# A change to a kernel

A Trainium2 kernel in raw Bass. Each change is traced through the code before it is run; then its result is given, and at the end why.

## The inputs

From the reference program:

~~~python
D_MODEL = 1024
BATCH = 1
SEQ = 1024
DEPTH = 1
DEC_BATCH = 8
DEC_SEQ = 16
PAST_LEN = 128
CHUNK = 64
N_META = 16
QBLOCK = 128
H_A = 4
DK_A = 32
DV_A = 64
GATE_RANK = 16
GATE_TAU = 16.0
H_B = 4
DH_B = 64
CONV_W = 4
H_C = 8
HKV_C = 2
DH_C = 64
H_IDX = 4
D_IDX = 32
TOPK_KEYS = 256
N_EXPERTS = 16
N_GROUPS = 4
TOPK_GROUPS = 1
TOP_K = 2
D_EXPERT = 256
W_A = H_A * DV_A
W_B = H_B * DH_B
W_C = H_C * DH_C
D_MIX = W_A + W_B + W_C
LN_EPS = 1e-5
ALPHA = (2 * DEPTH) ** 0.25
BETA = (8 * DEPTH) ** -0.25
_SPLITS = (
    ('a_q', H_A * DK_A), ('a_k', H_A * DK_A), ('a_v', W_A), ('a_g', GATE_RANK), ('a_r', W_A),
    ('b_qk', 2 * W_B), ('b_v', W_B), ('b_i', H_B), ('b_f', H_B), ('b_o', W_B),
    ('c_q', W_C), ('c_k', HKV_C * DH_C), ('c_v', HKV_C * DH_C),
    ('c_qi', H_IDX * D_IDX), ('c_w', H_IDX), ('c_ki', D_IDX),
)
D_IN = sum(n for _, n in _SPLITS)
kernel_name = 'hybrid_gla_mlstm_dsa_moe_stream_step'
~~~

The reference program's inputs, by name, type and shape:

~~~text
x_prompt: float32 [1, 1024, 1024]
x_sample: float32 [8, 16, 1024]
cache_k: float32 [1, 8, 128, 2, 64]
cache_v: float32 [1, 8, 128, 2, 64]
cache_kidx: float32 [1, 8, 128, 32]
state_gla: float32 [1, 8, 4, 32, 64]
state_mlstm_c: float32 [1, 8, 4, 64, 64]
state_mlstm_n: float32 [1, 8, 4, 64]
state_mlstm_m: float32 [1, 8, 4]
state_conv: float32 [1, 8, 3, 512]
meta_tokens: float32 [16, 1024]
ln_in_g: float32 [1024]
ln_in_b: float32 [1024]
w_in: float32 [1, 1024, 2748]
b_in: float32 [1, 2748]
w_gla_gate: float32 [1, 16, 128]
b_gla_gate: float32 [1, 128]
g_gla_norm: float32 [1, 256]
conv_w: float32 [1, 4, 512]
conv_b: float32 [1, 512]
b_forget: float32 [1, 4]
g_mlstm_norm: float32 [1, 256]
w_out: float32 [1, 1024, 1024]
ln1_g: float32 [1, 1024]
ln1_b: float32 [1, 1024]
w_router: float32 [1024, 16]
b_router: float32 [16]
w_gate: float32 [1, 16, 1024, 256]
w_up: float32 [1, 16, 1024, 256]
w_down: float32 [1, 16, 256, 1024]
ln2_g: float32 [1, 1024]
ln2_b: float32 [1, 1024]
~~~

## The kernel

This version passes the check below. Parts that the changes do not touch are left out, as marked.

~~~python
from contextlib import ExitStack
import concourse.bass as bass
import numpy as np
from concourse import mybir
F32 = mybir.dt.float32
I32 = mybir.dt.int32
U32 = mybir.dt.uint32
BF16 = mybir.dt.bfloat16
ALU = mybir.AluOpType
ACT = mybir.ActivationFunctionType
AX = mybir.AxisListType
ds = bass.ds
P = 128
D = 1024
KD = D // P
SEQ, NSEQ, SLEN, META = 1024, 8, 16, 16
NT = SEQ // P
SAMPLE = NT
MT = NT + 1
TOK = SEQ + NSEQ * SLEN
TT = TOK // P
ALL = TOK + META
PROMPT = META + SEQ
# ... lines 24 to 26 left out
HC, KVC, DHC = 8, 2, 64
HI, DI = 4, 32
# ... lines 29 to 35 left out
AV, AR, BV, BO, CV, CK, CI, CW = 0, 256, 512, 768, 1024, 1152, 1280, 1312
TM, TG = 1320, 440
F_QI, F_KI, F_AQ, F_AK, F_BQ, F_BK, F_CQ, F_CK, F_MISC = 0, 1, 2, 3, 4, 6, 8, 12, 13
FM = 14
# ... lines 40 to 49 left out
    def __init__(self, eng, sem, base=0):
        self.eng, self.sem, self.base, self.k = eng, sem, base, 0
    def link(self, ins):
        self.k += 1
        ins.then_inc(self.sem, 1)
        self.eng.wait_ge(self.sem, self.base + self.k)
# ... lines 56 to 69 left out
def cols(m, name):
    a, b = CONSTS[name]
    return m.const[:, a:b]
class Bump:
    def __init__(self, m, tag, start, end):
        self.m, self.tag, self.o, self.end = m, tag, start, end
    def __call__(self, name, shape, dtype=F32):
        n = int(np.prod(shape[1:])) * 4
        at = self.o
        self.o = at + (n + 31) // 32 * 32
        assert self.o <= self.end, (self.tag, name, self.o - self.end)
        return self.m.at(self.tag + name, shape, at, dtype)
def over(ap, shape):
    return ap.broadcast_to(shape)
def phase_norm_in(nc, m, d):
    with ExitStack() as ctx:
        sem = Semaphores(nc, "p1_")
        al = Bump(m, "p1_", m.FMO + F_AQ * ALL * 4, m.HTO)
        m.wtm, m.btm = al("wtm", [P, KD, TM]), al("btm", [P, TM])
        m.own_o = al.o
        al = Bump(m, "p1_", m.SCR, m.END)
        gb, x, h0 = al("gb", [P, 2, D]), al("x", [P, 3, D]), al("h0", [P, 3, D])
        stats, mv = al("stats", [P, 3, 2, 6]), al("mv", [P, 3, 4])
        pT = [ctx.enter_context(nc.psum_tensor(f"p1_T{i}", [P, 4, P], F32)) for i in range(4)]
        gb_in, consts_in, w_in = sem("gb_in"), sem("consts_in"), sem("w_in")
        x_in, h0_out = [sem(f"x_in{i}") for i in range(3)], [sem(f"h0_out{i}") for i in range(3)]
        dve_own, act_own, scaled = sem("dve_own"), sem("act_own"), sem("scaled")
        var_ready, rstd_ready, xn_ready, h0_ready = sem("var_ready"), sem("rstd_ready"), sem("xn_ready"), sem("h0_ready")
        turned, hT_copied = sem("turned"), sem("hT_copied")
        ctx.enter_context(sem)
        with nc.Block() as block:
# ... lines 101 to 173 left out
                def copy(r, u, rows=P):
                    t = 3 * r + u
                    dst = m.hT[:, :, ds(META + t * P, P)] if rows == P else m.hT[:, :, 0:META]
                    act.wait_ge(h0_ready, t + 1)
                    if rows == P:
                        act.dma_start(m.h0_dram[ds(t * P, P), :], h0[:, u, :]).then_inc(h0_out[u], 16)
                    for b in range(2):
                        act.wait_ge(turned, 2 * t + b + 1)
                        nc.scalar.copy(dst[:, 4 * b:4 * b + 4, :], pT[b][:, :, 0:rows]).then_inc(hT_copied, 1)
# ... lines 183 to 199 left out
            def _(pe):
                pe.wait_ge(consts_in, 16)
                def turn(r, u, rows=P):
                    t = 3 * r + u
                    pe.wait_ge(h0_ready, t + 1)
                    for b in range(2):
                        if not isinstance(r, int) or r or u:
                            pe.wait_ge(hT_copied, 2 * t - 1 + b)
                        for k in range(4):
                            mm = nc.tensor.transpose(pT[b][:, k, 0:rows], h0[0:rows, u, (4 * b + k) * P:(4 * b + k + 1) * P],
                                                     cols(m, "ident")[0:rows, 0:rows])
                        mm.then_inc(turned, 1)
# ... lines 212 to 217 left out
SK = 2 * P
NK = [META + P * (t + 1) for t in range(NT)] + [SK]
KEY_AT = [sum(NK[:t]) for t in range(TT + 1)]
LATE = (NT - 2, NT - 1)
EXTRA = 4
SCORE_AT = [sum(NK[s] for s in range(t) if (s in LATE) == (t in LATE)) for t in range(TT)] + [
    sum(NK[t] for t in range(TT) if t not in LATE) + EXTRA]
# ... lines 225 to 230 left out
def q_cols(t):
    return slice(META + P * t, META + P * t + P)
# ... lines 233 to 235 left out
def key_bias(nc, own, m, t, taken):
    N, at = NK[t], KEY_AT[t]
# ... lines 238 to 245 left out
def phase_project(nc, m, d):
    with ExitStack() as ctx:
        sem = Semaphores(nc, "p2_")
        m.bias = m.at("key_bias", [P, KEY_AT[TT]], m.END - TT * 1024 - BIAS_BYTES, BF16)
        al = Bump(m, "p2_", m.SCR, m.END - TT * 1024 - BIAS_BYTES)
        w, score = al("w", [P, 2, KD, P]), al("score", [P, SCORE_AT[TT]])
        hist, up, wc = al("hist", [P, 4, NSEQ, 3]), al("up", [P, NSEQ, SLEN + 3]), al("wc", [P, 4, 5])
        last_p, last_s = al("last_p", [P, 4, 3]), al("last_s", [P, 4, NSEQ, 3])
        both = Bump(m, "p2_", al.o, al.o + 8192)
        relu = al("relu", [P, 4, 512])
# ... lines 256 to 274 stand in the diff
            @block.sync
            def _(sp):
                for u in range(2):
                    sp.dma_start(w[:, u, :, :], d["w_fm"][u, :, :, :]).then_inc(w_in[u], 16)
                sp.dma_start(bfm[:, :], d["b_fm"]).then_inc(b_in, 16)
                sp.dma_start(kiC[:, :, :], d["kiT_cache"]).then_inc(kiC_in, 16)
                sp.dma_start(hist[:, :, :, :], d["conv_hist"]).then_inc(conv_in, 16)
                sp.dma_start(wc[:, :, :], d["conv_wb"]).then_inc(conv_in, 16)
                with sp.Fori(1, FM // 2) as r:
                    for u in range(2):
                        sp.wait_ge(fm_ready, 6 * r + (3 * u - 3))
# ... lines 286 to 290 left out
                sp.wait_ge(bias_added, len(groups))
                n = 0
                for name, c, width in (("k", CK, 128), ("v", CV, 128), ("kidx", CI, DI)):
                    out = d["p_" + name]
                    sp.dma_start(out[0:META, :], m.tm[0:META, MT, c:c + width]).then_inc(rows_out, 16)
                    sp.dma_start(out[META:PROMPT, :].rearrange("(j p) c -> p j c", p=P),
                                   m.tm[:, 0:NT, c:c + width]).then_inc(rows_out, 16)
                    sp.dma_start(d["s_" + name], m.tm[:, SAMPLE, c:c + width]).then_inc(rows_out, 16)
                    n += 3
                sp.wait_ge(rows_out, 16 * n)
            @block.gpsimd
            def _(pool):
# ... lines 303 to 315 left out
                for c in range(4):
# ... lines 317 to 331 left out
                    for j in range(1, 4):
# ... lines 333 to 336 left out
                        ins = g.tensor_tensor(accs, accs, parts, ALU.add)
                        if j < 3:
                            own.link(ins)
                    ins.then_inc(acc_ready, 1)
                for c in range(2):
                    pool.wait_ge(silu_ready, 3 + c)
# ... lines 343 to 353 stand in the diff
                        free(c)
                        for k in range(KD):
                            mm = nc.tensor.matmul(ps[3 * u + c][:, 0:b - a], w[:, u, k, :], m.hT[:, k, a:b],
# ... lines 357 to 365 stand in the diff
                        pe.wait_ge(qiz_ready, 1)
                    for a, b in key_spans(t):
# ... lines 368 to 374 stand in the diff
                                for i in range(NSEQ):
                                    nc.tensor.matmul(bank[:, 0:P], qiz[i_rows(h), i, :], kiC[i_rows(h), i, :],
                                                     start=i == 0, stop=i == NSEQ - 1)
                                mm = nc.tensor.matmul(bank[:, P:SK], m.fm[i_rows(h), F_QI, q_cols(t)],
# ... lines 379 to 395 stand in the diff
                    for u in range(2):
                        tile(r, u, lambda c: pe.wait_ge(fm_copied, 6 * r + (3 * u + c - 5)))
            @block.scalar
            def _(act):
                act.wait_ge(b_in, 16)
                def feature_tile(r, u):
                    for c, (a, b) in enumerate(spans):
                        act.wait_ge(fm_ready, 6 * r + (3 * u + c + 1))
                        nc.scalar.activation(m.fm[:, 2 * r + u, a:b], ps[3 * u + c][:, 0:b - a], ACT.Identity,
# ... lines 405 to 410 stand in the diff
                        for h in range(HI):
# ... lines 412 to 423 stand in the diff
                with act.Fori(1, F_BK // 2) as r:
                    for u in range(2):
# ... lines 426 to 430 left out
                    nc.scalar.activation(m.fm[:, F_BQ + c, :], acc[:, :], ACT.Silu).then_inc(silu_ready, 1)
# ... lines 432 to 441 stand in the diff
                        for h in range(HI):
                            n_raw += 1
# ... lines 444 to 452 stand in the diff
                    own.link(nc.vector.memset(score_of(m, score, t, NK[t] - 64, NK[t])[0:64], NEG))
                own.link(nc.vector.memset(score[:, SCORE_AT[NT] + SK:SCORE_AT[TT]], 3e38))
                new = score_of(m, score, NT, P, SK)
                own.link(nc.vector.tensor_tensor(new, new, cols(m, "otherseq"), ALU.add))
                for t in range(TT):
# ... lines 458 to 463 left out
                    src = score_of(m, score, t, 0, N if t < NT else N + EXTRA)
                    def a_round(k):
                        nc.vector.max(top[:, :], src).then_inc(round_own, 1)
                        dve.wait_ge(round_own, 2 * k + 1)
                        nc.vector.match_replace(src, top[:, :], src, TAKEN).then_inc(round_own, 1)
# ... lines 469 to 481 left out
    own.link(nc.scalar.activation(out, out, ACT.Exp, scale=-1.0))
    return nc.scalar.activation(out, out, ACT.Ln, bias=1.0)
def phase_gla(nc, m, d):
    with ExitStack() as ctx:
        sem = Semaphores(nc, "p4_")
        al = Bump(m, "p4_", m.HTO, m.CO)
# ... lines 488 to 491 left out
        al = Bump(m, "p4_", m.SCR, m.END - TT * 1024 - BIAS_BYTES)
# ... lines 493 to 495 left out
        kdT, S, upd = al("kdT", [P, 2, P]), al("S", [P, 256]), al("upd", [P, 256])
# ... lines 497 to 499 left out
        pA, pK, pO, pS = (ctx.enter_context(nc.psum_tensor("p4_" + n, [P, 512], F32)) for n in "AKOS")
        par_in, s0_in, out = sem("par_in"), sem("s0_in"), sem("out")
        z_ready, soft_ready, cum_ready, exps_ready = sem("z_ready"), sem("soft_ready"), sem("cum_ready"), sem("exps_ready")
        dve_own, act_own, pool_own = sem("dve_own"), sem("act_own"), sem("pool_own")
# ... lines 504 to 506 left out
        o_ready, o_copied, upd_ready, state_ready = sem("o_ready"), sem("o_copied"), sem("upd_ready"), sem("state_ready")
        zeroed, state_done, vz_ready, sample_upd = sem("zeroed"), sem("state_done"), sem("vz_ready"), sem("sample_upd")
# ... lines 509 to 614 left out
                def copies(t, u, rows=P):
                    act.wait_ge(kdT_ready, t + 1)
                    nc.scalar.copy(kdT[0:rows, u, :], pK[0:rows, 0:P]).then_inc(kdT_copied, 1)
# ... lines 618 to 640 left out
                    nc.tensor.transpose(pK[:, 0:P], kd[:, u, :], cols(m, "ident")).then_inc(kdT_ready, 1)
# ... lines 642 to 653 left out
                nc.tensor.transpose(pK[0:META, 0:P], kd[:, 0, 0:META], cols(m, "ident")).then_inc(kdT_ready, 1)
# ... lines 655 to 680 left out
def phase_mlstm(nc, m, d):
    with ExitStack() as ctx:
        sem = Semaphores(nc, "p5_")
        nlast, mlast = m.at("p5_nlast", [P, 2, NSEQ], m.HTO + 7 * ALL * 4 + 3264), m.at("p5_mlast", [P, NSEQ + 1], m.HTO + 7 * ALL * 4 + 3328)
        VE = DVA + 1
        al = Bump(m, "p5_", m.HTO, m.CO)
# ... lines 687 to 691 left out
        al = Bump(m, "p5_", m.SCR, m.END - TT * 1024 - BIAS_BYTES)
# ... lines 693 to 695 left out
        al = Bump(m, "p5_", m.FMO + F_AQ * ALL * 4, m.FMO + F_BQ * ALL * 4)
# ... lines 697 to 699 left out
        pA, pM, pK, pI, pN, pC, pX, pY = (ctx.enter_context(nc.psum_tensor("p5_" + n, [P, 512], F32)) for n in "AMKINCXY")
# ... lines 701 to 846 left out
                def output(t):
                    own.link(nc.vector.scalar_tensor_tensor(den[:, :], tot[:, :, DVA], -1.0, tot[:, :, DVA], ALU.mult, ALU.max))
                    own.link(nc.vector.tensor_tensor(den[:, :], den[:, :], gtm[:, t, 3, :], ALU.max))
                    own.link(nc.vector.reciprocal(den[:, :], den[:, :]))
                    own.link(nc.vector.tensor_tensor(heads4(m.tm[:, t, BV:BV + 256]), tot[:, :, 0:DVA], head(den[:, :]), ALU.mult))
# ... lines 852 to 904 left out
                        mm = nc.tensor.transpose(banks[g][0:META, P:2 * P], gates[:, 0:META], cols(m, "ident"))
# ... lines 906 to 914 left out
                        mm = nc.tensor.transpose(pK[0:rows, P * p:P * p + P], m.fm[:, F_BK + p, src], cols(m, "ident"))
# ... lines 916 to 970 left out
def phase_dsa(nc, m, d):
    with ExitStack() as ctx:
        sem = Semaphores(nc, "p6_")
        GQ = HC // KVC
        al = Bump(m, "p6_", m.HTO, m.CO)
# ... lines 976 to 997 stand in the diff
        n_logits = {(t, h): sum(1 for x in logits if x[:2] <= (t, h)) for t, h in heads}
        def blocks(t):
            return [(META + P * j, P) for j in range(t + 1)] + [(0, META)] if t < NT else [(0, P), (P, P)]
        groups = [(n, g) for n, (t, h) in enumerate(heads) for g in range(-(-len(blocks(t)) // 4))]
        ctx.enter_context(sem)
        with nc.Block() as block:
            @block.sync
            def _(sp):
                sp.dma_start(g[:, :, :], d["g_norms"].partition_broadcast(P)).then_inc(g_in, 16)
                sp.dma_start(kC[:, :, :], d["kT_cache"]).then_inc(caches_in, 16)
                sp.dma_start(vC[:, :, :], d["v_cache"]).then_inc(caches_in, 16)
                sp.wait_ge(caches_in, 32)
            @block.gpsimd
            def _(pool):
# ... lines 1012 to 1014 left out
                each = lambda ap: over(ap.unsqueeze(3), [P, 2, 4, 64])
                def head_sums(out, src):
                    n = 32
                    while n:
                        dst = tree[:, :, :, 0:n] if n > 1 else out.unsqueeze(3)
                        chain.link(nc.gpsimd.tensor_tensor(dst, src[:, :, :, 0:n], src[:, :, :, n:2 * n], ALU.add))
                        src, n = tree, n // 2
                for t in range(TT):
# ... lines 1023 to 1025 left out
                    nc.gpsimd.tensor_tensor(heads4(cen[:, t, :, :]), o, each(mean[:, t, :, :]), ALU.subtract).then_inc(centred, 1)
                    pool.wait_ge(centred, t + 1)
# ... lines 1028 to 1036 stand in the diff
                                          own(m.fm[:, F_CQ + c, :])).then_inc(qz_ready, 1)
                pool.wait_ge(g_in, 16)
                pool.wait_ge(rstd_ready, 1)
                for t in range(TT):
                    c4, gate = cen[:, t, :, :], halves(t)[:, :, 1, :]
# ... lines 1042 to 1060 stand in the diff
                rounds = per_tile * len(LATE)
                for t in range(TT):
                    for h in range(HC):
                        g = t * HC + h
                        while n_round < rounds and n_round * sum(weight) < rounds * sum(weight[:g + 1]):
                            late = LATE[n_round // per_tile]
                            src = score_of(m, None, late, 0, NK[late])
                            own.link(nc.vector.max(top[:, :], src))
                            own.link(nc.vector.match_replace(src, top[:, :], src, TAKEN))
                            n_round += 1
                            if n_round % per_tile == 0:
# ... lines 1072 to 1082 stand in the diff
                        dve.wait_ge(masked, n_log)
                        if len(ks) > 1:
                            own.link(nc.vector.tensor_reduce(pmax[:, g % 2, 3:4], pmax[:, g % 2, 0:len(ks)], AX.X, ALU.max))
                            top_col = 3
                        else:
# ... lines 1088 to 1145 stand in the diff
                def logit_products(g):
                    nonlocal n_log
                    t, h = heads[g]
                    if g == NT * HC:
                        pe.wait_ge(caches_in, 32)
                        pe.wait_ge(qz_ready, 4)
                    q = m.fm[kv_rows(h), F_CQ + h % GQ, q_cols(t)]
                    for a, b in key_spans(t):
                        if n_log >= 4:
                            pe.wait_ge(masked, n_log - 3)
                        bank = pL[n_log % 4]
                        if t < NT:
                            mm = nc.tensor.matmul(bank[:, 0:b - a], q, m.fm[kv_rows(h), F_CK, a:b])
                        else:
                            for i in range(NSEQ):
                                nc.tensor.matmul(bank[:, 0:P], qz[kv_rows(h), h % GQ, i, :], kC[kv_rows(h), i, :],
                                                 start=i == 0, stop=i == NSEQ - 1)
                            mm = nc.tensor.matmul(bank[:, P:SK], q, m.fm[kv_rows(h), F_CK, PROMPT:ALL])
                        mm.then_inc(logit_ready, 1)
                        n_log += 1
                n_turned = 0
                def turn(g):
# ... lines 1168 to 1209 stand in the diff
        al = Bump(m, "p7_", m.FMO, m.CO)
# ... lines 1211 to 1220 stand in the diff
            "w_in dve_own act_own pool_own y_turned yT_copied mixed pre_ready var_ready rstd_ready xn_ready "
            "h1_ready h1_turned h1T_copied routed r_copied").split())
        h0_in, h1_out = [sem(f"h0_in{u}") for u in range(3)], [sem(f"h1_out{u}") for u in range(3)]
        ctx.enter_context(sem)
        with nc.Block() as block:
# ... lines 1226 to 1278 left out
            def _(act):
                own = Chain(act, act_own)
                def y_copy(t):
# ... lines 1282 to 1289 stand in the diff
                        act.wait_ge(routed, t - 1)
                    for b in range(2):
                        nc.scalar.copy(hT[:, t % 2, 4 * b:4 * b + 4, :], pH[:, 4 * b:4 * b + 4, :]).then_inc(h1T_copied, 1)
                y_copy(0)
                for t in range(TT):
# ... lines 1295 to 1301 left out
                    nc.scalar.activation(mv[:, u, 3:4], mv[:, u, 3:4], ACT.Exp, scale=-0.5).then_inc(rstd_ready, 1)
                h_copy(TT - 1)
            @block.tensor
# ... lines 1305 to 1321 stand in the diff
                    pe.wait_ge(h1_ready, t + 1)
                    if t:
                        pe.wait_ge(h1T_copied, 2 * t)
                    for k in range(KD):
                        mm = nc.tensor.transpose(pH[:, k, :], h1[:, t % 3, k * P:(k + 1) * P], cols(m, "ident"))
# ... lines 1327 to 1335 left out
                pe.wait_ge(w_in, 16 * (KD + 2))
# ... lines 1337 to 1350 left out
def phase_route(nc, m, d):
    with ExitStack() as ctx:
        sem = Semaphores(nc, "p8_")
        al = Bump(m, "p8_", m.SCR, m.END - 1024)
        T16 = lambda n: al(n, [P, TT, NE])
        s, sb, e1, e2, both, tmp, pos = (T16(n) for n in ("s", "sb", "e1", "e2", "both", "tmp", "pos"))
# ... lines 1357 to 1361 left out
        before, count = al("before", [P, TT, NE]), al("count", [P, NE])
# ... lines 1363 to 1366 left out
        rows = al("rows", [P, 2, TT, 2], I32)
# ... lines 1368 to 1378 left out
        w_first, own_s, b_in, exp_in, exp_out, both_ready, ranked, table_ready, filled, scattered, table_in = (sem(n) for n in (
# ... lines 1380 to 1494 left out
        sem = Semaphores(nc, "p9_")
        al = Bump(m, "p9_", m.MOE_O, m.CO)
        wgu, wd = m.wgu, m.wd
        x, xT, ys = al("x", [P, 3, D]), al("xT", [P, 3, KD, P]), al("ys", [P, 3, D])
        al = Bump(m, "p9_", m.SCR, m.END)
        he, sg, heT = al("he", [P, 3, DE]), al("sg", [P, 3, DE]), al("heT", [P, 3, 2, P])
        entry, gate = al("entry", [P, 3, 2], I32), al("gate", [P, 3, 1], I32)
        pT = ctx.enter_context(nc.psum_tensor("p9_T", [P, KD, P], F32))
        pG = [ctx.enter_context(nc.psum_tensor(f"p9_G{i}", [P, 512], F32)) for i in range(3)]
        pH = ctx.enter_context(nc.psum_tensor("p9_H", [P, 2, P], F32))
        pY = ctx.enter_context(nc.psum_tensor("p9_Y", [P, 2, 512], F32))
        (w_in, gather_held, gate_ready, entry_ready, turned, xT_copied, gu_ready, silu_ready, he_ready, h_turned, heT_ready, y_ready, ys_ready, held) = (
            sem(n) for n in "w_in gather_held gate_ready entry_ready turned xT_copied gu_ready silu_ready he_ready h_turned heT_ready y_ready ys_ready held".split())
# ... lines 1508 to 1621 left out
                def turn(r, u, later):
                    t = 3 * r + u
                    pe.wait_ge(x_in[u], 16 * r + 16)
                    if later or u:
                        pe.wait_ge(xT_copied, 2 * t)
                    for k in range(KD):
                        mm = nc.tensor.transpose(pT[:, k, :], x[:, u, k * P:(k + 1) * P], cols(m, "ident"))
                    mm.then_inc(turned, 1)
# ... lines 1630 to 1648 left out
                        mm = nc.tensor.transpose(pH[:, k, :], he[:, u, k * P:(k + 1) * P], cols(m, "ident"))
# ... lines 1650 to 1691 left out
        sem = Semaphores(nc, "pa_")
        al = Bump(m, "pa_", m.TMO + 1024, m.CO)
# ... lines 1694 to 1698 left out
        (g_in, dve_own, act_own, sum_ready, var_ready, rstd_ready, scaled, y_ready) = (sem(n) for n in (
            "g_in dve_own act_own sum_ready var_ready rstd_ready scaled y_ready").split())
# ... lines 1701 to 1763 left out
    def at(name, shape, offset, dtype=F32):
        return nc.alloc_sbuf_tensor_at(name, shape, dtype, offset=base + offset)
    m.at = at
    m.TMO = 0
    m.FMO = m.TMO + (TT + 1) * TM * 4
# ... lines 1769 to 1772 left out
    m.tm = at("tm", [P, TT + 1, TM], m.TMO)
    m.fm = at("fm", [P, FM, ALL], m.FMO)
    m.hT = at("hT", [P, KD, ALL], m.HTO)
# ... lines 1776 to 1810 left out
    s, at = {}, 0
# ... lines 1812 to 1817 left out
    wt, bt = pick([s["a_v"], s["a_r"], s["b_v"], s["b_o"], s["c_v"], s["c_k"], s["c_ki"], s["c_w"], TM - CW - 4])
# ... lines 1819 to 1841 left out
    rows = lambda n, *s: g[n].reshape(*s)
# ... lines 1843 to 1852 left out
    P, NSEQ = 128, 8
# ... lines 1854 to 1881 left out
~~~

## The check

Each version is built for the chip and then run in the instruction-level simulator with its race detector on. The run must end, and the outputs must be finite and agree with the reference within bounds. A version can fail by a data race, a semaphore race, a deadlock, NaN or inf, wrong values, a read of memory that it has not written, or a refusal by the build. The simulator fills memory that was never written with NaN and refuses most reads of bytes that still belong to an earlier tile.

## Change 1, to the kernel above

~~~diff
--- before.py
+++ after.py
@@ -256,19 +256,20 @@
         acc, part = both("acc", [P, ALL]), both("part", [P, PROMPT // 2 + P])
         al = Bump(m, "p2_", m.END - TT * 1024, m.END)
         m.late_score = al("late_score", [P, sum(NK[t] for t in LATE)])
-        bfm, top, wt = al("bfm", [P, FM]), al("top", [P, 8]), al("wt", [P, TT, HI])
+        bfm, top = al("bfm", [P, FM]), al("top", [P, 8])
         al = Bump(m, "p2_", m.own_o, m.HTO)
         qiz, kiC = al("qiz", [P, NSEQ, P]), al("kiC", [P, NSEQ, P])
         ps = [ctx.enter_context(nc.psum_tensor(f"p2_{i}", [P, 512], F32)) for i in range(6)]
         w_in = [sem("w_in0"), sem("w_in1")]
-        (b_in, rows_out, kiC_in, wt_ready, wt_copied, fm_ready, fm_copied, tm_ready, tm_copied, bias_added, zeroed, qiz_ready,
+        (b_in, rows_out, kiC_in, fm_ready, fm_copied, tm_ready, tm_copied, bias_added, zeroed, qiz_ready,
          raw_ready, relu_ready, relu_used, dve_own, round_own, conv_in, pool_own, acc_ready, silu_ready, keys_scaled, conv_out) = (sem(n) for n in (
-            "b_in rows_out kiC_in wt_ready wt_copied fm_ready fm_copied tm_ready tm_copied bias_added zeroed qiz_ready "
+            "b_in rows_out kiC_in fm_ready fm_copied tm_ready tm_copied bias_added zeroed qiz_ready "
             "raw_ready relu_ready relu_used dve_own round_own conv_in pool_own acc_ready silu_ready keys_scaled conv_out").split())
         spans = [(0, 512), (512, 1024), (1024, ALL)]
         i_rows = lambda h: slice(DI * h, DI * h + DI)
         n_relu = HI * sum(len(key_spans(t)) for t in range(TT))
-        groups = [(t, g) for t in range(TT + 1) for g in range(3)]
+        groups = [(t, 2) for t in range(TT + 1)] + [(t, g) for t in range(TT + 1) for g in range(2)]
+        EARLY_TM = TT + 1
         rows_of = lambda t: META if t == MT else P
         ctx.enter_context(sem)
         with nc.Block() as block:
@@ -343,11 +344,6 @@
                     g.tensor_scalar(m.fm[:, F_BK + c, :], m.fm[:, F_BK + c, :], DHB ** -0.5, None, ALU.mult).then_inc(keys_scaled, 1)
             @block.tensor
             def _(pe):
-                for t in range(TT):
-                    for k in range(KD):
-                        mm = nc.tensor.matmul(ps[5][:, HI * t:HI * t + HI], m.hT[:, k, q_cols(t)], m.wtm[:, k, CW:CW + HI],
-                                              start=k == 0, stop=k == KD - 1)
-                mm.then_inc(wt_ready, 1)
                 def tile(r, u, free):
                     pe.wait_ge(w_in[u], 16 * r + 16)
                     for c, (a, b) in enumerate(spans):
@@ -357,9 +353,22 @@
                                                   start=k == 0, stop=k == KD - 1)
                         mm.then_inc(fm_ready, 1)
                 tile(0, 0, lambda c: None)
-                tile(0, 1, lambda c: pe.wait_ge(wt_copied, 1) if c == 2 else None)
+                tile(0, 1, lambda c: None)
+                def token_tile(n):
+                    t, g = groups[n]
+                    rows = rows_of(t)
+                    for k in range(KD):
+                        stream = m.hT[:, k, q_cols(t)] if rows == P else m.hT[:, k, 0:META]
+                        mm = nc.tensor.matmul(ps[n % 6][0:rows, 0:TG], stream, m.wtm[:, k, g * TG:(g + 1) * TG],
+                                              start=k == 0, stop=k == KD - 1)
+                    mm.then_inc(tm_ready, 1)
+                for n in range(EARLY_TM):
+                    if n < 6:
+                        pe.wait_ge(fm_copied, n + 1)
+                    else:
+                        pe.wait_ge(tm_copied, n - 5)
+                    token_tile(n)
                 n_raw = 0
-                pe.wait_ge(fm_copied, 6)
                 for t in range(TT):
                     if t == NT:
                         pe.wait_ge(kiC_in, 16)
@@ -368,7 +377,9 @@
                         for h in range(HI):
                             if n_raw >= 6:
                                 pe.wait_ge(relu_ready, n_raw - 5)
-                            bank = ps[n_raw % 6]
+                            else:
+                                pe.wait_ge(tm_copied, EARLY_TM - 5 + n_raw)
+                            bank = ps[(EARLY_TM + n_raw) % 6]
                             if t < NT:
                                 mm = nc.tensor.matmul(bank[:, 0:b - a], m.fm[i_rows(h), F_QI, q_cols(t)], m.fm[i_rows(h), F_KI, a:b])
                             else:
@@ -379,17 +390,11 @@
                                                       m.fm[i_rows(h), F_KI, PROMPT:ALL])
                             mm.then_inc(raw_ready, 1)
                             n_raw += 1
-                for n, (t, g) in enumerate(groups):
-                    if n >= 6:
+                pe.wait_ge(relu_ready, n_raw)
+                for n in range(EARLY_TM, len(groups)):
+                    if n >= EARLY_TM + 6:
                         pe.wait_ge(tm_copied, n - 5)
-                    elif n == 0:
-                        pe.wait_ge(relu_ready, n_raw)
-                    rows = rows_of(t)
-                    for k in range(KD):
-                        stream = m.hT[:, k, q_cols(t)] if rows == P else m.hT[:, k, 0:META]
-                        mm = nc.tensor.matmul(ps[n % 6][0:rows, 0:TG], stream, m.wtm[:, k, g * TG:(g + 1) * TG],
-                                              start=k == 0, stop=k == KD - 1)
-                    mm.then_inc(tm_ready, 1)
+                    token_tile(n)
                 for u in range(2):
                     tile(1, u, lambda c: pe.wait_ge(tm_copied, len(groups) - 5 + 3 * u + c))
                 with pe.Fori(2, FM // 2) as r:
@@ -405,6 +410,12 @@
                                              bias=bfm[:, ds(2 * r + u, 1)]).then_inc(fm_copied, 1)
                 for u in range(2):
                     feature_tile(0, u)
+                def token_copy(n):
+                    t, g = groups[n]
+                    act.wait_ge(tm_ready, n + 1)
+                    nc.scalar.copy(m.tm[0:rows_of(t), t, g * TG:(g + 1) * TG], ps[n % 6][0:rows_of(t), 0:TG]).then_inc(tm_copied, 1)
+                for n in range(EARLY_TM):
+                    token_copy(n)
                 n_raw = 0
                 for t in range(TT):
                     for a, b in key_spans(t):
@@ -412,12 +423,11 @@
                             act.wait_ge(raw_ready, n_raw + 1)
                             if n_raw >= 4:
                                 act.wait_ge(relu_used, n_raw - 3)
-                            nc.scalar.activation(relu[:, n_raw % 4, 0:b - a], ps[n_raw % 6][:, 0:b - a], ACT.Relu,
+                            nc.scalar.activation(relu[:, n_raw % 4, 0:b - a], ps[(EARLY_TM + n_raw) % 6][:, 0:b - a], ACT.Relu,
                                                  scale=DI ** -0.5 * HI ** -0.5).then_inc(relu_ready, 1)
                             n_raw += 1
-                for n, (t, g) in enumerate(groups):
-                    act.wait_ge(tm_ready, n + 1)
-                    nc.scalar.copy(m.tm[0:rows_of(t), t, g * TG:(g + 1) * TG], ps[n % 6][0:rows_of(t), 0:TG]).then_inc(tm_copied, 1)
+                for n in range(EARLY_TM, len(groups)):
+                    token_copy(n)
                 act.wait_ge(bias_added, len(groups))
                 nc.scalar.activation(m.tm[:, 0:TT, AR:AR + 256], m.tm[:, 0:TT, AR:AR + 256], ACT.Silu)
                 nc.scalar.activation(m.tm[:, 0:TT, BO:BO + 256], m.tm[:, 0:TT, BO:BO + 256], ACT.Sigmoid)
@@ -432,10 +442,7 @@
             @block.vector
             def _(dve):
                 own = Chain(dve, dve_own)
-                dve.wait_ge(wt_ready, 1)
-                nc.vector.tensor_tensor(wt[:, :, :], ps[5][:, 0:TT * HI].rearrange("p (t h) -> p t h", h=HI),
-                                        over(m.btm[:, CW:CW + HI].unsqueeze(1), [P, TT, HI]), ALU.add).then_inc(wt_copied, 1)
-                dve.wait_ge(wt_copied, 1)
+                dve.wait_ge(bias_added, EARLY_TM)
                 n_raw = 0
                 for t in range(TT):
                     for a, b in key_spans(t):
@@ -444,9 +451,9 @@
                             dve.wait_ge(relu_ready, n_raw)
                             r, out = relu[:, (n_raw - 1) % 4, 0:b - a], score_of(m, score, t, a, b)
                             if h == 0:
-                                ins = nc.vector.tensor_scalar(out, r, wt[:, t, h:h + 1], None, ALU.mult)
+                                ins = nc.vector.tensor_scalar(out, r, m.tm[:, t, CW + h:CW + h + 1], None, ALU.mult)
                             else:
-                                ins = nc.vector.scalar_tensor_tensor(out, r, wt[:, t, h:h + 1], out, ALU.mult, ALU.add)
+                                ins = nc.vector.scalar_tensor_tensor(out, r, m.tm[:, t, CW + h:CW + h + 1], out, ALU.mult, ALU.add)
                             ins.then_inc(relu_used, 1)
                             dve.wait_ge(relu_used, n_raw)
                 for t in range(NT):
@@ -976,22 +983,21 @@
         qz = al("qz", [P, 4, NSEQ, P])
         kC, vC = al("kC", [P, NSEQ, P]), al("vC", [P, NSEQ, P])
         al = Bump(m, "p6_", m.SCR, m.END - TT * 1024 - BIAS_BYTES)
-        logit = al("logit", [P, 2, PROMPT])
-        pT = al("pT", [P, 2, NT + 1, P])
+        logit = al("logit", [P, 3, PROMPT])
+        pT = [al("pT0", [P, NT + 1, 2, P]), Bump(m, "p6_", m.FMO, m.FMO + F_AQ * ALL * 4)("pT1", [P, NT + 1, 2, P])]
         pmax, nmax, total, rden = (al(n, s) for n, s in (("pmax", [P, 2, 4]), ("nmax", [P, 2]),
-                                                               ("total", [P, 2, HC]), ("rden", [P, HC])))
+                                                               ("total", [P, 3]), ("rden", [P, 3])))
         top, sq, g = al("top", [P, 8]), al("sq", [P, 2, 256]), al("g", [P, 2, 256])
         tree = al("tree", [P, 2, 4, 32])
         mean, var = al("mean", [P, TT, 2, 4]), al("var", [P, TT, 2, 4])
         cen = m.at("p6_cen", [P, TT, 2, 256], m.FMO + F_BQ * ALL * 4)
-        pTz = m.at("p6_pTz", [P, NSEQ, P], m.FMO + F_AQ * ALL * 4)
         pL = [ctx.enter_context(nc.psum_tensor(f"p6_L{i}", [P, 512], F32)) for i in range(4)]
         pP = [ctx.enter_context(nc.psum_tensor(f"p6_P{i}", [P, 4, P], F32)) for i in range(2)]
         pO = [ctx.enter_context(nc.psum_tensor(f"p6_O{i}", [P, 512], F32)) for i in range(2)]
         (g_in, norm_own, pool_own, centred, var_ready, rstd_ready, caches_in, zeroed, qz_ready, dve_own, logit_ready,
-         masked, nmax_ready, exp_ready, turned, pT_copied, o_ready, o_used, act_own) = (sem(n) for n in (
+         masked, nmax_ready, exp_ready, turned, pT_copied, o_ready, o_used, rden_ready, normal_ready, full_copied) = (sem(n) for n in (
             "g_in norm_own pool_own centred var_ready rstd_ready caches_in zeroed qz_ready dve_own logit_ready "
-            "masked nmax_ready exp_ready turned pT_copied o_ready o_used act_own").split())
+            "masked nmax_ready exp_ready turned pT_copied o_ready o_used rden_ready normal_ready full_copied").split())
         kv_rows = lambda h: slice(64 * (h // GQ), 64 * (h // GQ) + 64)
         heads = [(t, h) for t in range(TT) for h in range(HC)]
         logits = [(t, h, s) for t, h in heads for s in range(len(key_spans(t)))]
@@ -1028,9 +1034,8 @@
                     chain.link(nc.gpsimd.tensor_tensor(sq[:, :, :], cen[:, t, :, :], cen[:, t, :, :], ALU.mult))
                     head_sums(var[:, t, :, :], heads4(sq[:, :, :]))
                 nc.gpsimd.tensor_scalar(var[:, :, :, :], var[:, :, :, :], 1.0 / 64, EPS, ALU.mult, ALU.add).then_inc(var_ready, 1)
-                nc.gpsimd.memset(pTz[:, :, :], 0.0).then_inc(zeroed, 1)
                 nc.gpsimd.memset(qz[:, :, :, :], 0.0).then_inc(zeroed, 1)
-                pool.wait_ge(zeroed, 2)
+                pool.wait_ge(zeroed, 1)
                 own = lambda ap: ap[:, PROMPT:ALL].rearrange("p (i t) -> p i t", t=SLEN)
                 for c in range(4):
                     nc.gpsimd.tensor_copy(bass.AP(qz, c * NSEQ * P, [[4 * NSEQ * P, P], [P + SLEN, NSEQ], [1, SLEN]]),
@@ -1042,19 +1047,19 @@
                     chain.link(nc.gpsimd.tensor_tensor(heads4(c4), heads4(c4), each(var[:, t, :, :]), ALU.mult))
                     chain.link(nc.gpsimd.tensor_tensor(c4, c4, g[:, :, :], ALU.mult))
                     nc.gpsimd.tensor_tensor(gate, gate, c4, ALU.mult)
-            def finish(dve, own, t):
-                dve.wait_ge(o_ready, (t + 1) * HC)
-                dve.wait_ge(centred, t + 1)
-                own.link(nc.vector.reciprocal(rden[:, :], total[:, t % 2, :]))
-                for c, first in ((AV, 0), (BV, GQ)):
-                    ins = nc.vector.tensor_tensor(m.tm[:, t, c:c + 256].rearrange("p (h v) -> p h v", v=64),
-                                                  pO[t % 2][:, 64 * first:64 * first + 256].rearrange("p (h v) -> p h v", v=64),
-                                                  over(rden[:, first:first + GQ].unsqueeze(2), [P, GQ, 64]), ALU.mult)
-                    ins.then_inc(o_used, 1)
-                dve.wait_ge(o_used, 2 * t + 2)
             @block.vector
             def _(dve):
                 own = Chain(dve, dve_own)
+                def reciprocal(g):
+                    dve.wait_ge(exp_ready, g + 1)
+                    nc.vector.reciprocal(rden[:, g % 3:g % 3 + 1], total[:, g % 3:g % 3 + 1]).then_inc(rden_ready, 1)
+                def output(q):
+                    t, j = q // 4, q % 4
+                    dve.wait_ge(o_ready, q + 1)
+                    dve.wait_ge(centred, t + 1)
+                    c = (AV, BV)[j // 2] + P * (j % 2)
+                    for i in range(2):
+                        nc.vector.tensor_copy(m.tm[64 * i:64 * i + 64, t, c:c + P], pO[q % 2][0:64, P * i:P * i + P]).then_inc(o_used, 1)
                 n_log = n_round = 0
                 weight = [NK[t] for t in range(LATE[1]) for h in range(HC)]
                 per_tile = TOPK_P // 8
@@ -1072,11 +1077,12 @@
                                 key_bias(nc, own, m, late, src)
                         if g >= 2:
                             dve.wait_ge(exp_ready, g - 1)
-                            dve.wait_ge(turned, sum(1 for x in groups if x[0] <= g - 2))
+                        if g >= 3:
+                            dve.wait_ge(turned, sum(1 for x in groups if x[0] <= g - 3))
                         ks = key_spans(t)
                         for s, (a, b) in enumerate(ks):
                             dve.wait_ge(logit_ready, n_log + 1)
-                            nc.vector.tensor_tensor_reduce(logit[:, g % 2, a:b], pL[n_log % 4][:, 0:b - a],
+                            nc.vector.tensor_tensor_reduce(logit[:, g % 3, a:b], pL[n_log % 4][:, 0:b - a],
                                                            m.bias[:, KEY_AT[t] + a:KEY_AT[t] + b], 1.0,
                                                            -3e38, ALU.add, ALU.max, pmax[:, g % 2, s:s + 1]).then_inc(masked, 1)
                             n_log += 1
@@ -1088,58 +1094,62 @@
                             top_col = 0
                         nc.vector.tensor_scalar(nmax[:, g % 2:g % 2 + 1], pmax[:, g % 2, top_col:top_col + 1], -DHC ** -0.5, None,
                                                 ALU.mult).then_inc(nmax_ready, 1)
-                        if h == 1 and t > 0:
-                            finish(dve, own, t - 1)
-                finish(dve, own, TT - 1)
+                        if g:
+                            reciprocal(g - 1)
+                        if g >= 5 and g % 2:
+                            output((g - 5) // 2)
+                reciprocal(len(heads) - 1)
+                output(len(heads) // 2 - 2)
+                output(len(heads) // 2 - 1)
             @block.scalar
             def _(act):
                 own = Chain(act, norm_own)
                 def exponent(g):
                     t, h = heads[g]
                     act.wait_ge(nmax_ready, g + 1)
-                    if t >= 2 and h == 0:
-                        act.wait_ge(o_used, 2 * (t - 2) + 2)
-                    nc.scalar.activation(logit[:, g % 2, 0:NK[t]], logit[:, g % 2, 0:NK[t]], ACT.Exp, scale=DHC ** -0.5,
-                                         bias=nmax[:, g % 2:g % 2 + 1], accum_out=total[:, t % 2, h:h + 1]).then_inc(exp_ready, 1)
+                    if g >= 3:
+                        act.wait_ge(rden_ready, g - 2)
+                    nc.scalar.activation(logit[:, g % 3, 0:NK[t]], logit[:, g % 3, 0:NK[t]], ACT.Exp, scale=DHC ** -0.5,
+                                         bias=nmax[:, g % 2:g % 2 + 1], accum_out=total[:, g % 3:g % 3 + 1]).then_inc(exp_ready, 1)
+                def normalise(g):
+                    t, h = heads[g]
+                    act.wait_ge(rden_ready, g + 1)
+                    act.wait_ge(exp_ready, g + 1)
+                    nc.scalar.activation(logit[:, g % 3, 0:NK[t]], logit[:, g % 3, 0:NK[t]], ACT.Copy,
+                                         scale=rden[:, g % 3:g % 3 + 1]).then_inc(normal_ready, 1)
                 n_turned = 0
                 def copies(g):
                     nonlocal n_turned
                     t, h = heads[g]
                     bl = blocks(t)
+                    q = g // 2
+                    if q >= 2:
+                        act.wait_ge(o_ready, q - 1)
                     for k in range(-(-len(bl) // 4)):
                         act.wait_ge(turned, n_turned + 1)
-                        if g >= 2:
-                            act.wait_ge(o_ready, g - 1)
                         part = bl[4 * k:4 * k + 4]
                         bank = pP[n_turned % 2]
                         full = [x for x in part if x[1] == P]
-                        if t == NT:
-                            act.wait_ge(zeroed, 2)
-                            if g > NT * HC:
-                                act.wait_ge(o_ready, g)
-                            nc.scalar.copy(bass.AP(pTz, 0, [[NSEQ * P, P], [P + SLEN, NSEQ], [1, SLEN]]),
-                                           bank[:, 0, :].rearrange("p (i t) -> p i t", t=SLEN)).then_inc(act_own, 1)
-                            nc.scalar.copy(pT[:, g % 2, 0, :], bank[:, 1, :]).then_inc(pT_copied, 1)
-                        else:
+                        if full:
+                            ins = nc.scalar.copy(pT[q % 2][:, 4 * k:4 * k + len(full), g % 2, :], bank[:, 0:len(full), :])
+                        if len(full) < len(part):
                             if full:
-                                ins = nc.scalar.copy(pT[:, g % 2, 4 * k:4 * k + len(full), :], bank[:, 0:len(full), :])
-                            if len(full) < len(part):
-                                if full:
-                                    ins.then_inc(act_own, 1)
-                                ins = nc.scalar.copy(pT[0:META, g % 2, 4 * k + len(full), :], bank[0:META, len(full), :])
-                            ins.then_inc(pT_copied, 1)
+                                ins.then_inc(full_copied, 1)
+                            ins = nc.scalar.copy(pT[q % 2][0:META, 4 * k + len(full), g % 2, :], bank[0:META, len(full), :])
+                        ins.then_inc(pT_copied, 1)
                         n_turned += 1
-                for g in range(len(heads)):
-                    t, h = heads[g]
+                for g in range(len(heads) + 2):
                     if g == 3 * HC:
                         act.wait_ge(var_ready, 1)
                         flat = var[:, :, :, :].rearrange("p t g h -> p (t g h)")
                         own.link(nc.scalar.activation(flat, flat, ACT.Ln))
                         nc.scalar.activation(flat, flat, ACT.Exp, scale=-0.5).then_inc(rstd_ready, 1)
-                    exponent(g)
-                    if g:
-                        copies(g - 1)
-                copies(len(heads) - 1)
+                    if g < len(heads):
+                        exponent(g)
+                    if 1 <= g <= len(heads):
+                        normalise(g - 1)
+                    if g >= 2:
+                        copies(g - 2)
             @block.tensor
             def _(pe):
                 n_log = 0
@@ -1168,42 +1178,45 @@
                     nonlocal n_turned
                     t, h = heads[g]
                     bl = blocks(t)
-                    pe.wait_ge(exp_ready, g + 1)
+                    pe.wait_ge(normal_ready, g + 1)
                     for k in range(-(-len(bl) // 4)):
                         if n_turned >= 2:
                             pe.wait_ge(pT_copied, n_turned - 1)
                         for j, (a, n) in enumerate(bl[4 * k:4 * k + 4]):
-                            mm = nc.tensor.transpose(pP[n_turned % 2][0:n, j, :], logit[:, g % 2, a:a + n], cols(m, "ident"))
+                            mm = nc.tensor.transpose(pP[n_turned % 2][0:n, j, :], logit[:, g % 3, a:a + n], cols(m, "ident"))
                         mm.then_inc(turned, 1)
                         n_turned += 1
-                def values(g):
+                def values(q):
+                    g = 2 * q
                     t, h = heads[g]
                     bl = blocks(t)
-                    pe.wait_ge(pT_copied, sum(1 for x in groups if x[0] <= g))
-                    if h == 0 and t >= 2:
-                        pe.wait_ge(o_used, 2 * t - 2)
-                    out = pO[t % 2][:, 64 * h:64 * h + 64]
+                    pe.wait_ge(pT_copied, sum(1 for x in groups if x[0] <= g + 1))
+                    if q >= 2:
+                        pe.wait_ge(o_used, 2 * (q - 2) + 2)
+                    out = pO[q % 2][0:64, 0:2 * P]
+                    turned_p = pT[q % 2]
                     c = CV + 64 * (h // GQ)
                     if t == NT:
-                        pe.wait_ge(act_own, sum(1 for tt, hh in heads[:NT * HC] if len(blocks(tt)) % 4 != 1) + h + 1)
+                        nc.tensor.matmul(out, m.tm[:, SAMPLE, c:c + 64], turned_p[:, 1, :, :].rearrange("p h t -> p (h t)"),
+                                         start=True, stop=False, skip_group_check=True)
+                        each = out.rearrange("p (h t) -> p h t", h=2)
                         for i in range(NSEQ):
-                            nc.tensor.matmul(out, pTz[:, i, :], vC[:, i, c - CV:c - CV + 64], start=i == 0, stop=False)
-                        mm = nc.tensor.matmul(out, pT[:, g % 2, 0, :], m.tm[:, SAMPLE, c:c + 64], start=False, stop=True)
+                            own = slice(SLEN * i, SLEN * i + SLEN)
+                            mm = nc.tensor.matmul(each[:, :, own], vC[:, i, c - CV:c - CV + 64], turned_p[:, 0, :, own],
+                                                  start=False, stop=i == NSEQ - 1, skip_group_check=True)
                     else:
                         for j, (a, n) in enumerate(bl):
                             src = m.tm[0:n, j if n == P else MT, c:c + 64]
-                            mm = nc.tensor.matmul(out, pT[0:n, g % 2, j, :], src, start=j == 0, stop=j == len(bl) - 1)
+                            mm = nc.tensor.matmul(out, src, turned_p[0:n, j, :, :].rearrange("p h t -> p (h t)"),
+                                                  start=j == 0, stop=j == len(bl) - 1)
                     mm.then_inc(o_ready, 1)
-                for g in range(len(heads)):
-                    t, h = heads[g]
-                    logit_products(g)
-                    if g:
-                        turn(g - 1)
-                    if g > 1:
-                        values(g - 2)
-                turn(len(heads) - 1)
-                values(len(heads) - 2)
-                values(len(heads) - 1)
+                for g in range(len(heads) + 3):
+                    if g < len(heads):
+                        logit_products(g)
+                    if 2 <= g < len(heads) + 2:
+                        turn(g - 2)
+                    if g >= 4 and g % 2 == 0:
+                        values(g // 2 - 2)
 def phase_out(nc, m, d):
     with ExitStack() as ctx:
         sem = Semaphores(nc, "p7_")
@@ -1211,10 +1224,11 @@
         w, wr, gb = al("w_out", [P, KD, D]), al("w_router", [P, KD, NE]), al("gb", [P, 2, D])
         h0, pre, h1 = (al(n, [P, 3, D]) for n in ("h0", "pre", "h1"))
         al = Bump(m, "p7_", m.SCR, m.END)
-        yT, hT = al("yT", [P, 2, KD, P]), al("h1T", [P, 2, KD, P])
+        MAJOR = (2, 3, 6, 7)
+        yT, hT = al("yT", [P, 2, 4, P]), al("h1T", [P, 2, KD, P])
         stats, mv = al("stats", [P, 3, 2, 6]), al("mv", [P, 3, 4])
         m.rl = m.at("router_logits", [P, TT, NE], m.END - 1024)
-        pT, pH = ctx.enter_context(nc.psum_tensor("p7_T", [P, KD, P], F32)), ctx.enter_context(nc.psum_tensor("p7_H", [P, KD, P], F32))
+        pT, pH = ctx.enter_context(nc.psum_tensor("p7_T", [P, 4, P], F32)), ctx.enter_context(nc.psum_tensor("p7_H", [P, KD, P], F32))
         pY, pR = ctx.enter_context(nc.psum_tensor("p7_Y", [P, 2, 512], F32)), ctx.enter_context(nc.psum_tensor("p7_R", [P, 512], F32))
         (w_in, dve_own, act_own, pool_own, y_turned, yT_copied, mixed, pre_ready, var_ready, rstd_ready, xn_ready,
          h1_ready, h1_turned, h1T_copied, routed, r_copied) = (sem(n) for n in (
@@ -1282,8 +1296,7 @@
                     act.wait_ge(y_turned, t + 1)
                     if t >= 2:
                         act.wait_ge(mixed, t - 1)
-                    for b in range(2):
-                        nc.scalar.copy(yT[:, t % 2, 4 * b:4 * b + 4, :], pT[:, 4 * b:4 * b + 4, :]).then_inc(yT_copied, 1)
+                    nc.scalar.copy(yT[:, t % 2, :, :], pT[:, :, :]).then_inc(yT_copied, 1)
                 def h_copy(t):
                     act.wait_ge(h1_turned, t + 1)
                     if t >= 2:
@@ -1305,17 +1318,18 @@
             def _(pe):
                 def turn(t):
                     if t:
-                        pe.wait_ge(yT_copied, 2 * t)
-                    for k in range(KD):
-                        mm = nc.tensor.transpose(pT[:, k, :], m.tm[:, t, k * P:(k + 1) * P], cols(m, "ident"))
+                        pe.wait_ge(yT_copied, t)
+                    for i, k in enumerate(MAJOR):
+                        mm = nc.tensor.transpose(pT[:, i, :], m.tm[:, t, k * P:(k + 1) * P], cols(m, "ident"))
                     mm.then_inc(y_turned, 1)
                 def mix(t):
-                    pe.wait_ge(yT_copied, 2 * t + 2)
+                    pe.wait_ge(yT_copied, t + 1)
                     if t:
                         pe.wait_ge(pre_ready, t)
                     for b in range(2):
                         for k in range(KD):
-                            mm = nc.tensor.matmul(pY[:, b, :], yT[:, t % 2, k, :], w[:, k, 512 * b:512 * b + 512],
+                            y = yT[:, t % 2, MAJOR.index(k), :] if k in MAJOR else m.tm[:, t, k * P:(k + 1) * P]
+                            mm = nc.tensor.matmul(pY[:, b, :], y, w[:, k, 512 * b:512 * b + 512],
                                                   start=k == 0, stop=k == KD - 1)
                     mm.then_inc(mixed, 1)
                 def turn_h1(t):
~~~

### Trace

1. The diff in order.
- p2: `wt`, `wt_ready`, `wt_copied` go. `groups` is reordered with the ten `(t, 2)` first, and `EARLY_TM = 10`.
- p2 PE: `token_tile` runs n=0..9 before the raw scores, and raw banks become `(EARLY_TM + n_raw) % 6`.
- p2 ACT: `token_copy` is split the same way. DVE waits `bias_added` and reads `m.tm[..CW + h..]`.
- p6 buffers: `logit` has 3 slots, `pT` is two tiles (one at `m.FMO`), `total` and `rden` are `[P, 3]`, and `pTz` goes. Semaphores `rden_ready`, `normal_ready`, `full_copied` are new.
- p6 flow: `reciprocal`, `normalise`, transposed head-pair `values(q)` and `output(q)` replace `finish`. `zeroed` counts to 1.
- p7: only chunks `MAJOR = (2, 3, 6, 7)` are transposed. `yT_copied` rises once per tile, and the other chunks feed the matmul from `m.tm`.

2. p2 banks. TT=9, so there are 30 groups. `tile(0,0)` and `tile(0,1)` fill ps[0..5]. Token n<6 waits `fm_copied, n + 1`, which is exactly bank n's evacuation. n=6 waits `tm_copied` 1 and n=9 waits 4. Raw 0 uses bank 10%6=4, last held by token 4, and waits `tm_copied` 10-5+0=5. Raw 5 uses bank 3, held by token 9, and waits 10. From raw 6 the wait is `relu_ready, n_raw - 5`, the release of the bank six back. After `pe.wait_ge(relu_ready, n_raw)` tokens 10..15 meet free banks, and token 16 waits `tm_copied` 11. `tile(1,0)`, c=0 waits 25, and group 24 was bank 0's last user. The banks close.

3. The removed `pe.wait_ge(fm_copied, 6)` ordered reads of F_QI and F_KI. Is that order lost? Token 5 waits `fm_copied` 6 on the same PE queue before any raw product. Closed.

4. Score weights. Group 2 covers columns 880..1319, and CW=1312..1315 lies inside. `m.tm[:, t, CW+h]` gets the ACT copy, then the bias. `dve.wait_ge(bias_added, EARLY_TM)` covers the ten early groups. The later groups touch columns 0..879, so no byte is shared. The bias-adding lines are left out. ACT needs all of `bias_added` before `act.Fori`, while the convolution needs tiles produced there, so the additions precede the convolution. Whether anything ahead of them waits for DVE is not printed. The printed DVE prefix makes no `bias_added` increment, so the adder must be another queue; the gpsimd opening lines are elided. `wtm` overlays features from F_AQ; ACT writes those only after every `tm_ready` and the full `bias_added`.

5. p6 space. `logit` 12480, `pT0` 9216, four small tiles 128, `top` 32, `sq` and `g` 4096, `tree` 1024, `mean` and `var` 576: 27552 bytes. p2 puts in the same region 8192+12192+384+608+96+64+384+8192=30112 bytes, so it fits. `pT1` needs 9216 of 2*1168*4=9344. It covers F_QI and F_KI, which no printed p6 line reads. `cen` starts at feature 4.

6. Slot reuse of `logit[g % 3]`. DVE at head g waits `turned` through g-3; that turn waited `normal_ready` g-2, so both ACT passes are done. `nmax[g%2]` waits `exp_ready, g - 1`. `total[g%3]` is overwritten by exponent(g) after `rden_ready, g - 2`, i.e. reciprocal(g-3). `rden[g%3]` is overwritten by reciprocal(g) after `exp_ready` g+1, and exponent(g) stands behind normalise(g-3) on ACT, which the Trainium skill's PSUM page calls strict FIFO. The in-place normalise waits both `rden_ready` and `exp_ready` at g+1, which covers the same-engine read-after-write.

7. Does the pipeline cycle? At iteration g=10, PE issues logits 10, turn(8), values(3). Turn(8) needs normalise(8), in ACT iteration 9, needing reciprocal(8) in DVE iteration 9. DVE 9 needs logits 9, `turned` through 6 (PE iteration 8), and then output(2), from PE iteration 8. values(3) needs copies(7) in ACT iteration 9, and `o_used` 4 from output(1) in DVE iteration 7. All point backward. Within turn, a third group (t=7) waits for the copy of the first; ACT reaches copies(g-2) after exponent(g) and normalise(g-1), needing only logits g, already issued. First trips: values(0) at PE 4, output(0) at DVE 5. Last: values(34) at 72, turn(71) at 73, values(35) at 74; DVE ends with outputs 34 and 35; ACT ends with copies(71) at 73. No cycle.

8. `pT` reuse. copies(g) with q=g//2 waits `o_ready, q - 1`, so values(q-2) has released `pT[q%2]`. values(q) waits for every copy group through head 2q+1. For t=7 and t=3 the last part is META alone, so `full` is empty and `ins` is still assigned. Where both copies exist, only the second raises `pT_copied`; ACT's FIFO puts the full-block copy first. `full_copied` has no waiter, which is harmless.

9. Products. lhsT is `m.tm[0:n, .., c:c+64]` and rhs is `[n, 256]`, so out is `[64, 256]`, 1 KiB in one bank. Heads 2q and 2q+1 share h//4. META uses 16 partitions on both sides. For the sample tile, does accumulation over column slices lose data? The first matmul has start=True over all 256 columns, setting every bit; the eight others use start=False on their 2×16 columns and add. By the Trainium skill's PSUM page, among fp32 matmuls like these only one with first_mm clears, so nothing is lost. Cached probabilities sit in block 0, new ones in block 1, matching `blocks(NT)`.

10. Output. `tensor_copy` writes `m.tm[64*i.., t, c:c+P]` from partitions 0..63 of `pO`. For i=1 the start goes from 0 to 64. The VectorE page's model tracks input and output start quadrants separately and names no ban. Both starts are quadrant-aligned. `pO` is released by `o_used` 2(q-2)+2. The pool reads AV and BV before `centred, t + 1`, which output waits for. PSUM totals 4+2+2 banks.

11. New operands: `ACT.Copy` takes `scale=rden[...]`, a `[P, 1]` fp32 pointer, as the ScalarE page allows. `zeroed` is raised only by the `qz` memset, and `pool.wait_ge(zeroed, 1)` matches; the ACT wait for 2 is gone.

12. p7 layout. j=0..3 gives columns 0, 128, 512, 640, i.e. chunks 0, 1, 4, 5, with row 64*i+v for head 2j+i. The old column was 64h+v in those chunks, so the row meets the same `w[:, k, :]` row. The rest is MAJOR and is still token-major. `m.tm` as lhsT is features by tokens. `yT_copied` waits t and t+1 match one increment per tile, and `mixed, t - 1` frees the slot. `m.tm` lies before `m.FMO`, so p7's buffers do not cover it.

13. No fault was found. The riskiest new access is the overwrite of `m.tm` with transposed output, closed by `dve.wait_ge(centred, t + 1)`, with `dve.wait_ge(bias_added, EARLY_TM)` second and partly resting on elided pool lines. The forecast is a pass.

Verdict before the run: it passes the check (chance of passing: 84 in 100).

### Result

The version passed the check.

## Why change 1 passed

A near version failed with a data race:

~~~text
PsumBankConflict: PSUM bank conflict (core 0): DVE READ(p6_O1) and the earlier PE WRITE(p6_O1) both use PSUM bank 7, partitions 0-31, and nothing orders them: the earlier instruction is PE instruction #1796 and engine DVE is only synchronized with PE instructions through #1787.
Prior Instruction I-7119 :  PE Matmult out=[dt.float32@p6_O1_set+112:[[512, 64], [128, 2], [1, 16]]] in=[dt.float32@p6_pT1_3672_set+112:[[2304, 128], [128, 2], [1, 16]], dt.float32@p6_vC_3669_set+960:[[1024, 128], [1, 64]]] start_tensor_calc=False stop_tensor_calc=True tile_size=(128, 64) tile_position=(0, 0)  update:S[p6_o_ready]++1
[cut]
~~~

From that version to this one:

~~~diff
--- before.py
+++ after.py
@@ -1218,5 +1218,4 @@
                     if g >= 4 and g % 2 == 0:
                         values(g // 2 - 2)
-                values(len(heads) // 2 - 1)
 def phase_out(nc, m, d):
     with ExitStack() as ctx:
~~~

The pipeline's tail is the delicate place. `for g in range(len(heads) + 3)` with 72 heads reaches g=74, where `values(g // 2 - 2)` is already `values(35)`, the last head pair. `o_ready` then reaches 36, which `output(35)` waits for, and nothing writes `pO[1]` afterwards.

The near version adds `values(len(heads) // 2 - 1)` after the loop, a second `values(35)`. Its only guard on the bank, `pe.wait_ge(o_used, 2 * (q - 2) + 2)`, asks for 68, which outputs 0 to 33 supply. So it may rewrite `pO[1]` while `output(35)` reads it.

The message agrees. `p6_O1` is `pO[35 % 2]`, and the matmul has the sample tile's form. Its `p6_vC` offset 960 is i=7 with the second key head's 64 columns. DVE is synchronised through #1787 and the conflicting write is #1796. The distance of nine fits one sample-tile call: one matmul plus eight. #1787 is therefore likely the end of the first `values(35)`.

The rule comes from the code's counts, the message, and the PSUM page, by which a TensorE write and a VectorE read of one bank and quadrant must be kept apart. The near version on a chip: not run.

The trace in hindsight. The forecast was right. Step 7 decided the place the near version breaks: "values(34) at 72, turn(71) at 73, values(35) at 74", one call per pair, recounted correct. Step 10 gives the bank's release count.

Step 7 is false in "needing only logits g": `exponent(g)` also waits `nmax_ready`, which DVE raises only after `turned` through g-3 and after the `output` calls of its earlier iterations with their `o_ready`. All of these come from earlier PE iterations, so no cycle follows.

Steps 6 and 8 lean on ACT's FIFO, which the PSUM page states for the queue and not as an order of completion. For `rden` the `turned` wait through g-3 also closes it.

Step 4 rested on left-out pool lines, and step 10 partly so; the pass settles both for the check, and the partition shift in step 10.

To carry over. When a software-pipelined loop's range is extended to drain its last stages, list the final trips of each stage and check that no leftover call after the loop repeats one, since a repeated producer can meet its slot's wait early and overwrite a bank still being read.
